# A change to a kernel

A Trainium2 kernel in raw Bass. Each change is traced through the code before it is run; then its result is given, and at the end why.

## The inputs

From the reference program:

~~~python
D_MODEL = 1024
BATCH = 1
SEQ = 512
DEPTH = 1
DEC_BATCH = 8
DEC_SEQ = 8
PAST_LEN = 1024
PAGE_SIZE = 128
N_ATT_HEADS = 16
ATT_HEAD_DIM = 64
N_KV_HEADS = 4
GQA = N_ATT_HEADS // N_KV_HEADS
ATT_WIDTH = N_ATT_HEADS * ATT_HEAD_DIM
KV_WIDTH = 2 * N_KV_HEADS * ATT_HEAD_DIM
BLK = 64
N_SEL = 16
WINDOW = 512
N_BRANCH = 3
Q_BLOCK = 128
N_BUCKETS = 32
MAX_DISTANCE = 128
SSD_HEADS = 16
SSD_HEAD_DIM = 64
SSD_INNER = SSD_HEADS * SSD_HEAD_DIM
SSD_GROUPS = 2
SSD_STATE = 128
CONV_W = 4
CONV_DIM = SSD_INNER + 2 * SSD_GROUPS * SSD_STATE
CHUNK = 128
D_MIX = ATT_WIDTH + SSD_INNER
D_FF = 2816
IN_SPLITS = (ATT_WIDTH, KV_WIDTH, KV_WIDTH, KV_WIDTH, N_BRANCH * N_ATT_HEADS, SSD_INNER, CONV_DIM, SSD_HEADS)
D_IN = ATT_WIDTH + 3 * KV_WIDTH + N_BRANCH * N_ATT_HEADS + SSD_INNER + CONV_DIM + SSD_HEADS
EPS = 1e-6
kernel_name = 'hymba_nsa_ssd_macaron_step'
~~~

The reference program's inputs, by name, type and shape:

~~~text
x_prompt: float32 [1, 512, 1024]
x_sample: float32 [8, 8, 1024]
cache_cmp_kv: float32 [1, 80, 128, 4, 2, 64]
cache_slc_kv: float32 [1, 80, 128, 4, 2, 64]
cache_win_kv: float32 [1, 8, 512, 4, 2, 64]
state_ssm: float32 [1, 8, 16, 64, 128]
state_conv: float32 [1, 8, 3, 1536]
page_table: int32 [8, 8]
rel_table: float32 [32, 16]
ffn1_pre: float32 [1, 1024]
ffn1_post: float32 [1, 1024]
ffn1_w_in: float32 [1, 1024, 5632]
ffn1_w_out: float32 [1, 2816, 1024]
mix_pre: float32 [1, 1024]
mix_post: float32 [1, 1024]
w_in: float32 [1, 1024, 5184]
w_out: float32 [1, 2048, 1024]
att_out_norm: float32 [1, 1024]
cmp_pe: float32 [1, 64, 2, 64]
w_cmp: float32 [1, 64, 2, 64, 64]
conv_w: float32 [1, 4, 1536]
conv_b: float32 [1, 1536]
dt_bias: float32 [1, 16]
a_log: float32 [1, 16]
d_skip: float32 [1, 16]
ssd_norm: float32 [1, 1024]
ffn2_pre: float32 [1, 1024]
ffn2_post: float32 [1, 1024]
ffn2_w_in: float32 [1, 1024, 5632]
ffn2_w_out: float32 [1, 2816, 1024]
~~~

## The kernel

This version passes the check below. Parts that the changes do not touch are left out, as marked.

~~~python
from contextlib import ExitStack
import numpy as np
import concourse.bass as bass
from concourse import mybir
F32 = mybir.dt.float32
I32 = mybir.dt.int32
F32R = mybir.dt.float32r
ALU = mybir.AluOpType
ACT = mybir.ActivationFunctionType
AXX = mybir.AxisListType.X
D_MODEL, SEQ, DEC_BATCH, DEC_SEQ, PAST_LEN, PAGE = 1024, 512, 8, 8, 1024, 128
N_HEADS, HD, N_KV, GQA = 16, 64, 4, 4
# ... lines 13 to 15 left out
SSD_INNER, CONV_DIM, D_MIX, D_FF, N_BRANCH = 1024, 1536, 2048, 2816, 3
# ... lines 17 to 20 left out
P = 128
NS = DEC_BATCH * DEC_SEQ
T = SEQ + NS
TILES = [(i * P, P) for i in range(SEQ // P)] + [(SEQ, NS)]
KD = D_MODEL // P
KF = D_FF // P
KC_XBC = CONV_DIM // P
PAGES = PAST_LEN // PAGE
# ... lines 29 to 66 left out
    block = (2 * (order % PAGES) + order // PAGES).astype(np.float32)
# ... lines 68 to 82 left out
class Chain:
    def __init__(self, eng, sem):
        self.eng, self.sem, self.n, self.base, self.per = eng, sem, 0, None, 0
    def link(self, ins):
        self.n += 1
        ins.then_inc(self.sem, 1)
        self.eng.wait_ge(self.sem, self.n if self.base is None else self.base + self.n)
# ... lines 90 to 97 left out
def build(nc, io, out):
    with ExitStack() as ctx:
# ... lines 100 to 119 left out
        rstd, sacc, sqr = norm_rows[:, 0, :], norm_rows[:, 1, :], norm_rows[:, 2:4, :]
# ... lines 121 to 130 left out
        def part(name, o, *dims, dt=F32):
            v = nc.alloc_sbuf_tensor_at(name, [P] + list(dims), dt, offset=arena_at + 4 * o)
            return v[tuple([slice(None)] * (len(dims) + 1))]
        PS = ctx.enter_context(nc.psum_tensor("PS", [P, 8, 512], F32))
        def at(o, *dims):
            n = int(np.prod(dims))
            assert o + n <= AW, (o, n)
            v = arena[:, o:o + n]
            if len(dims) == 1:
                return v
            names = "abcd"[:len(dims)]
            return v.rearrange("p (" + " ".join(names) + ") -> p " + " ".join(names),
                               **{c: d for c, d in zip(names[1:], dims[1:])})
# ... lines 144 to 154 left out
        class Pages:
            def __init__(self):
# ... lines 157 to 160 left out
                self.s_t, self.s_k, self.s_added, self.s_vc, self.s_ck, self.s_cross = (sem("cp_" + n) for n in ("t", "k", "added", "vc", "ck", "cross"))
# ... lines 162 to 192 left out
            def keep_values(self, dve, bank):
                dve.wait_ge(self.s_t, 1)
                dve.tensor_copy(vc_all[:, :, :].rearrange("n a (h e) -> n h a e", h=N_KV),
                                PS[0:ALL_PAGES, bank, :].rearrange("n (h a e) -> n h a e", h=N_KV, a=2)).then_inc(self.s_vc, 1)
        def setup(nrm, pages, x, ex):
# ... lines 198 to 235 left out
            ld_t, ld_s, ld_g, ld_x, s_mm, s_cv, s_bias, s_xt, s_g, s_scr, s_tab, s_fr = (
# ... lines 237 to 240 left out
            with nc.Block() as block:
# ... lines 242 to 260 left out
                def _(act):
# ... lines 262 to 285 left out
                    for c in range(2):
                        act.wait_ge(s_w[c], 64)
                        for q in range(4):
                            act.copy(weights(1 - c, c, q), weights(c, c, q)).then_inc(s_wc, 1)
                    act.wait_ge(s_xt, 10)
                    act.wait_ge(s_scr, 48)
                    for k in range(KD):
                        nrm.square(act, k)
# ... lines 294 to 297 left out
                    act.wait_ge(s_ch, 1)
                    act.mul(small[:, 2, :], small[:, 2, :], -1.0).then_inc(s_ch, 1)
                    act.wait_ge(s_ch, 2)
                    nrm.take_root(act)
# ... lines 302 to 308 stand in the diff
                        nrm.add(pool, k)
                @block.tensor
                def _(pe):
                    pe.wait_ge(s_cv, 3)
# ... lines 313 to 318 left out
                    m.then_inc(s_mm, 1)
# ... lines 320 to 327 left out
                    m.then_inc(s_mm, 1)
# ... lines 329 to 331 left out
                    for i, (t0, n) in enumerate(TILES):
                        for q in range(2):
# ... lines 334 to 340 left out
                            m.then_inc(s_mm, 1)
# ... lines 342 to 345 left out
                    pe.transpose(PS[:, 7, 64:124], gnat[0:60, 1, :], ident[0:60, 0:60]).then_inc(s_mm, 1)
# ... lines 347 to 366 left out
                def _(dve):
# ... lines 368 to 372 left out
                    dve.tensor_tensor(tab2[0:33, 1, :], tabl[0:33, :], tab2.bitcast(F32)[0:33, 0, :], ALU.subtract).then_inc(s_cv, 1)
# ... lines 374 to 376 left out
                    dve.wait_ge(s_mm, 1)
# ... lines 378 to 382 left out
                    dve.wait_ge(s_mm, 2)
# ... lines 384 to 393 left out
                    for i, (t0, n) in enumerate(TILES):
                        for q in range(2):
                            dve.wait_ge(s_mm, 3 + u)
# ... lines 397 to 399 left out
                    dve.wait_ge(s_mm, 13)
# ... lines 401 to 419 left out
                            if c == 0:
                                dve.wait_ge(ld_p[u % 4], 32 * EIGHT)
                            pages_set_out(u, c)
                    dve.wait_ge(s_out_of, 16)
# ... lines 424 to 430 stand in the diff
                n = int(np.prod(dims))
                if o is None:
                    assert n <= 3 * T
                    high = nc.alloc_sbuf_tensor_at(name + "_h", [P] + list(dims), F32R, offset=rows_at + 4 * T)
                    self.h = high[tuple([slice(None)] * (len(dims) + 1))]
                else:
                    self.h = part(name + "_h", o, *dims, dt=F32R)
                self.l = part(name + "_l", o + n if low is None else low, *dims, dt=F32R)
                self.h_f32 = self.h.bitcast(F32)
        HALF = T // 2
        def both(bank):
            return PS[:, bank:bank + 2, 0:HALF]
        def cut(row):
            return row.rearrange("p (a n) -> p a n", a=2)
        def product(pe, bank, w, wk, x, xk, start, stop):
            passes = [(w.h, x.h), (w.h, x.l), (w.l, x.h)]
            for j, (a, b) in enumerate(passes):
                for half in range(2):
                    m = pe.matmul(PS[:, bank + half, 0:HALF], a[:, wk, :], b[:, xk, half * HALF:(half + 1) * HALF],
                                  start=start and j == 0, stop=stop and j == 2)
            return m
        class Norm:
            def __init__(self, tag, src, own=None):
# ... lines 454 to 456 left out
                self.sq, self.acc, self.tot, self.root = (sem(tag + n) for n in ("_sq", "_acc", "_tot", "_root"))
# ... lines 458 to 487 left out
            def take_root(self, act, bank=6, parts=1):
                act.wait_ge(self.tot, parts)
                if self.floored:
                    act.activation(cut(rstd[:, :]), both(bank), ACT.Ln).then_inc(self.root, 1)
                else:
                    act.activation(cut(rstd[:, :]), both(bank), ACT.Ln, bias=eps_sb[:, 0:1]).then_inc(self.root, 1)
                act.wait_ge(self.root, 1)
                act.activation(rstd[:, :], rstd[:, :], ACT.Exp, scale=-0.5).then_inc(self.root, 1)
        class Tail:
# ... lines 497 to 499 left out
            def scale(self, dve, k):
                if k == 0:
                    dve.wait_ge(self.post.root, 2)
                dve.scalar_tensor_tensor(self.y[:, k, :], self.y[:, k, :], gT[:, 8 * self.gain + k:8 * self.gain + k + 1],
                                         rstd[:, :], ALU.mult, ALU.mult).then_inc(self.s_w, 1)
# ... lines 505 to 514 left out
        A_H = 16128
        A_W = A_H + KF * T
        A_EV = A_W + 7168
        A_RAW = A_EV + 3456
        A_Y = A_W + 6528
        A_XG = A_H + 5696
        A_FIRST = 13824
        A_T2 = 4 * 2304
        assert A_Y == 35328 and A_RAW + 4096 <= AW
        class Operands:
            B11, B21, T3, T1, T2, T4, B22 = range(7)
            def __init__(self, tag):
# ... lines 527 to 533 stand in the diff
                return self.all[:, k // 4:k // 4 + 6:5, 0, k % 4, :]
            def rows_h_f32(self, k):
                return self.all_f32[:, k // 4:k // 4 + 6:5, 0, k % 4, :]
            def rows_l(self, k):
                return self.all[:, k // 4:k // 4 + 6:5, 1, k % 4, :]
            def of(self, k, half):
                return self.all[:, k // 4 + 5 * half, 0, k % 4, :], self.all[:, k // 4 + 5 * half, 1, k % 4, :]
            def quarter(self, low, half):
# ... lines 542 to 548 stand in the diff
                self.wv = w_in.rearrange("(k p) n -> p k n", p=P)
            def load(self, sp, c):
                for side in range(2):
                    sp.dma_start(self.raw[c % 2][side], self.wv[:, :, c * P + side * D_FF:(c + 1) * P + side * D_FF]).then_inc(self.land[c % 2][side], 16)
            def landed(self, eng, c, side):
# ... lines 554 to 567 stand in the diff
            wS = Split(f"{tag}_ws", A_W + 5120, 2, 4, P)
            sums_R = part(f"{tag}_sr", A_W + 2048 + 1024, 2, 4, P)
            sums_S = part(f"{tag}_ss", A_W + 5120 + 1024, 2, 4, P)
            kept = [part(f"{tag}_kept{j}", A_EV + 864 * j, 3, HALF) for j in range(2)]
            part_e = [part(f"{tag}_e{j}", A_EV + 1728 + HALF * j, HALF) for j in range(2)]
            gate = [part(f"{tag}_gate{j}", A_EV + 2304 + T * j, T) for j in range(2)]
            h = part(f"{tag}_h", A_H, KF, T)
            hh, hl = part(f"{tag}_h_h", 0, KF, T, dt=F32R), part(f"{tag}_h_l", A_H, KF, T, dt=F32R)
            hh_f32 = hh.bitcast(F32)
            kp = KF // 2
            out_raw = [part(f"{tag}_out_raw0", A_RAW + 2048, kp, P), part(f"{tag}_out_raw1", A_RAW + 640, kp, P)]
            ow = [Split(f"{tag}_out_w0", None, kp, P, low=A_W), Split(f"{tag}_out_w1", A_W + 2048, kp, P, low=A_W + 5120)]
# ... lines 580 to 587 left out
            last = ahead is None
            ynat = at(9216, 5, D_MODEL)
            s_turn, s_kept, s_floor = sem(tag + "_turn"), sem(tag + "_kept"), sem(tag + "_floor")
            s_xh, s_xl, s_xg, s_sum, s_th, s_tl = (sem(f"{tag}_{n}") for n in ("xh", "xl", "xg", "xsum", "th", "tl"))
            s_hA, s_lA, s_hR, s_lR, s_hB, s_lB, s_hS, s_lS, s_r = (sem(f"{tag}_{n}") for n in ("wha", "wla", "whr", "wlr", "whb", "wlb", "whs", "wls", "wsum"))
            s_mm, s_c1, s_c7, s_c2, s_ga, s_gb, s_e, s_ha, s_hb, s_gr, s_silu, s_prod, s_hh, s_hl = (
# ... lines 594 to 601 stand in the diff
            def load_out(sp, s, m):
                sp.dma_start(out_raw[s], ov[:, s * kp:(s + 1) * kp, bass.ds(m * P, P)]).then_inc(out_land[s], 16)
            with nc.Block() as block:
                @block.sync
                def _(sp):
                    ex.load(sp, 1)
# ... lines 608 to 629 stand in the diff
                        early(sp)
                    with sp.Fori(1, KD) as m:
                        for s in range(2):
# ... lines 633 to 646 left out
                        sp.wait_ge(s_out, 16 * outs[0])
                @block.gpsimd
                def _(pool):
# ... lines 650 to 682 stand in the diff
                        xh, xl = x.block(j)
                        for k in range(KD // 2):
                            for n, (a, b) in enumerate([(wh, xh), (wh, xl), (wl, xh)]):
                                m = pe.matmul(PS[:, bank, 0:HALF], a[:, k, :], b[:, k, :], start=(start and k == 0 and n == 0),
# ... lines 687 to 729 stand in the diff
                    for k, side in ([(k, side) for k in range(KD) for side in range(2)] if tail is not None else
                                    [(k, side) for side in range(2) for k in range(KD)]):
                        if tail is not None and side == 0:
# ... lines 733 to 748 stand in the diff
                            for s in range(2):
                                pe.wait_ge(o_l[s], m + 1)
                                if s == 0 and not (known(m) and m < 2):
                                    pe.wait_ge(o_ev, m - 1)
                                for k in range(kp):
# ... lines 754 to 756 left out
                                    for n, (a, b) in enumerate([(ow[s].h, hh), (ow[s].h, hl), (ow[s].l, hh)]):
                                        for half in range(2):
                                            end = pe.matmul(PS[:, 2 * c + half, 0:HALF], a[:, k, :], b[:, q, half * HALF:(half + 1) * HALF],
                                                            start=(q == 0 and n == 0), stop=(q == KF - 1 and n == 2))
                                end.then_inc(o_mm[s], 1)
                    if last:
                        post_norm.total(pe)
                        for k in range(KD):
                            pe.wait_ge(left.s_res, k + 1)
                            if k == 3:
                                pe.wait_ge(post_norm.root, 2)
# ... lines 768 to 773 left out
                @block.scalar
                def _(act):
                    def scaled(k):
# ... lines 777 to 798 stand in the diff
                        act.copy(kept[c % 2][:, 0, :], PS[:, 4 * (c % 2), 0:HALF]).then_inc(s_c1, 1)
                    def keep_seventh(c):
                        act.wait_ge(s_mm, done(c, P7))
                        act.copy(kept[c % 2][:, 1, :], PS[:, 4 * (c % 2) + 2, 0:HALF]).then_inc(s_c7, 1)
                    def keep_second(c):
                        act.wait_ge(s_mm, done(c, P6))
                        act.copy(kept[c % 2][:, 2, :], PS[:, 4 * (c % 2), 0:HALF]).then_inc(s_c2, 1)
                    def silu(c):
                        act.wait_ge(s_gr, c + 1)
                        act.activation(gate[c % 2], gate[c % 2], ACT.Silu).then_inc(s_silu, 1)
                    def round_out(s, m):
                        act.wait_ge(out_land[s], (m + 1) * 16)
                        if known(m) and m == 0:
                            if s == 1:
                                act.wait_ge(s_mm, done(LAST, P5))
                        else:
                            act.wait_ge(o_mm[s], m)
                        act.copy(ow[s].h, out_raw[s]).then_inc(o_h[s], 1)
                    def round_h(n):
                        a, b, freed = SPREAD[n]
                        act.wait_ge(s_mm, done(LAST, freed))
# ... lines 820 to 853 stand in the diff
                            round_out(0, 0)
                        keep_seventh(c)
                        if c == LAST:
                            round_h(0)
                        keep_second(c)
                        if c < LAST:
                            round_R(c + 1)
                            round_B(c + 1)
# ... lines 862 to 865 left out
                    silu(LAST)
# ... lines 867 to 876 left out
                    if last:
                        post_norm.take_root(act)
                        for k in range(KD):
# ... lines 880 to 882 left out
                            act.copy(ynat[0:NS, 4, c0:c0 + P], PS[0:NS, b + 1, 0:P]).then_inc(s_kept, 1)
# ... lines 884 to 888 left out
                def _(dve):
                    def rest_of_rows(k):
                        dve.wait_ge(s_xh, k + 1)
                        dve.scalar_tensor_tensor(x.rows_l(k), cut(xT[:, k, :]), gain(k), x.rows_h_f32(k), ALU.mult, ALU.subtract).then_inc(s_xl, 1)
                    def first_x_sums():
                        dve.wait_ge(s_xg, KD)
                        dve.tensor_tensor(x.sums[x.T3], x.quarter(0, 1), x.quarter(1, 1), ALU.subtract).then_inc(s_sum, 1)
                        dve.tensor_tensor(x.sums[x.T1], x.quarter(0, 0), x.quarter(0, 1), ALU.subtract).then_inc(s_sum, 1)
                    def third_x_sum():
                        dve.wait_ge(s_sum, 2)
                        if tail is None:
                            dve.wait_ge(s_mm, 1)
# ... lines 901 to 939 stand in the diff
                        dve.tensor_tensor(h[:, c, 0:HALF], kept[c % 2][:, 2, :], PS[:, 4 * (c % 2) + 2, 0:HALF], ALU.subtract).then_inc(s_ha, 1)
                    def gate_second_half(c):
# ... lines 942 to 954 stand in the diff
                        if known(m) and m == 0:
                            dve.wait_ge(s_mm, done(LAST, P3 if s else P2))
                        dve.tensor_tensor(ow[s].l, out_raw[s], ow[s].h_f32, ALU.subtract).then_inc(o_l[s], 1)
                    def rest_of_h(n):
                        a, b, freed = SPREAD[n]
# ... lines 960 to 1005 stand in the diff
                        rest_of_B(c)
                        rest_of_S(c)
                        hidden(c - 1)
                        gate_first_half(c)
                        if c < LAST:
                            rest_of_A(c + 1)
                        else:
                            rest_of_out(0, 0)
                        difference(c)
                        if c == LAST:
                            rest_of_h(0)
                        up_second_half(c)
                        if c < LAST:
                            rest_of_R(c + 1)
                    rest_of_h(1)
                    up_first_half(LAST)
                    gate_second_half(LAST)
                    gate_scaled(LAST)
# ... lines 1024 to 1029 left out
                    for m in range(KD):
# ... lines 1031 to 1033 left out
                        if m == 0:
                            dve.tensor_tensor(floor, rstd[:, :], rstd[:, :], ALU.mult).then_inc(s_floor, 1)
# ... lines 1036 to 1038 left out
                        dve.tensor_copy(cut(y[:, m, :]), both(2 * (m % 2))).then_inc(o_ev, 1)
# ... lines 1040 to 1059 left out
        O_END = O_XP + KC_XBC * XP
        O_WCMP = O_Z + 5 * ATT_WIDTH + 5 * 48 + 256 + 5 * 2 * SEQ
# ... lines 1062 to 1091 left out
        def mixer_in(narrow, nrm, tail):
# ... lines 1093 to 1099 left out
            raw = [part(f"mq_raw{s}", -(-O_END // 8) * 8 + s * KD * P, KD, P) for s in range(2)]
# ... lines 1101 to 1122 left out
            s_cv, s_u, s_last, s_lt, s_row = (sem("cv_" + n) for n in ("taps", "silu", "last", "t", "row"))
            NX, NZ = KC_XBC // 2, SSD_INNER // P // 2
            s_dch, s_ach, s_sp = sem("dt_dch"), sem("dt_ach"), sem("dt_l")
            with nc.Block() as block:
                @block.sync
                def _(sp):
# ... lines 1129 to 1153 left out
                    for first, count, col in ((GQA, NX, COL_Z + SSD_INNER), (GQA + NX, NZ, COL_Z)):
                        with sp.Fori(0, count) as i:
                            for s in range(2):
                                sp.wait_ge(s_l[s], i + first)
                                sp.dma_start(raw[s], w_in[:, :, bass.ds(col + (2 * i + s) * P, P)]).then_inc(q_land[s], 16)
# ... lines 1159 to 1174 left out
                def _(pe):
# ... lines 1176 to 1192 left out
                    pe.wait_ge(nrm.root, 2)
# ... lines 1194 to 1255 left out
                def _(act):
                    def round_piece(p):
# ... lines 1258 to 1263 left out
                        act.copy(kvw[p % 2].h, kvr[p % 2] if p else narrow.first).then_inc(s_wh, 1)
                    def round_chunk(s, n, land_sem, value):
# ... lines 1266 to 1268 left out
                        act.copy(q_ws[s].h, raw[s]).then_inc(s_h[s], 1)
# ... lines 1270 to 1272 left out
                    for k in range(KD):
                        act.wait_ge(tail.s_res, k + 1)
# ... lines 1275 to 1279 left out
                    act.copy(rtok[:, 0:4], PS[:, 5, 0:4]).then_inc(s_rtc, 1)
                    act.copy(rtok[0:NS, 4:5], PS[0:NS, 5, 4:5]).then_inc(s_rtc, 1)
# ... lines 1282 to 1287 left out
                    def keep_samples(p, u):
                        act.wait_ge(mm, u + 1)
                        act.activation(nat[0:NS, p // 2, 4, 0:WP], PS[0:NS, u % 4, 0:WP], ACT.Copy, scale=rtok[0:NS, 4:5])
                        act.copy(nat[0:NS, p // 2, 4, WP:2 * WP], PS[64:64 + NS, u % 4, 0:WP]).then_inc(ev, 1)
# ... lines 1292 to 1308 left out
                    def silu(k):
                        act.wait_ge(s_cv, 8 * (k // 2) + 7 + k % 2)
                        act.wait_ge(s_last, 2 * (k // 2) + 2)
                        c = cv[k % 2]
                        act.activation(uT[:, k, 0:SEQ], c[:, 0:SEQ], ACT.Silu)
                        act.activation(uT[:, k, SEQ:T].rearrange("p (b t) -> p b t", t=DEC_SEQ),
                                       c[:, XP_S:XP].rearrange("p (b r) -> p b r", r=XP_RUN)[:, :, 0:DEC_SEQ],
                                       ACT.Silu).then_inc(s_u, 1)
# ... lines 1317 to 1335 left out
                def _(dve):
                    def rest_of_x(k):
                        dve.wait_ge(s_xh, k + 1)
                        dve.scalar_tensor_tensor(xh.l[:, k, :], xT[:, k, :], gain(k), xh.h_f32[:, k, :], ALU.mult, ALU.subtract).then_inc(s_xl, 1)
                    def rest_of_piece(p):
                        dve.wait_ge(s_wh, p + 1)
                        dve.tensor_tensor(kvw[p % 2].l, kvr[p % 2] if p else narrow.first, kvw[p % 2].h_f32, ALU.subtract).then_inc(s_wl, 1)
# ... lines 1343 to 1352 left out
                    dve.wait_ge(tail.s_res, KD)
# ... lines 1354 to 1356 left out
                    dve.wait_ge(nrm.root, 2)
                    dve.tensor_tensor(gates[0:64, 0:EARLY], PS[0:64, 6, 0:EARLY], rstd[0:64, 0:EARLY], ALU.mult).then_inc(s_ev2, 1)
                    dve.tensor_tensor(gates[64:P, EARLY:T], PS[64:P, 7, 0:T - EARLY], rstd[64:P, EARLY:T], ALU.mult).then_inc(s_ev2, 1)
# ... lines 1360 to 1904 left out
        SLOTS = 3
# ... lines 1906 to 1920 left out
        def attend_prompt():
# ... lines 1922 to 1935 left out
            raw = at(O_WCMP + 2 * HD * HD - 1024, 2, P)
# ... lines 1937 to 1959 left out
            BS, BT, BO, BK = 0, 3, 5, 7
# ... lines 1961 to 1977 left out
            with nc.Block() as block:
# ... lines 1979 to 2270 left out
                def _(dve):
# ... lines 2272 to 2294 left out
                    def finish(G):
                        kv, br, i = groups[G]
                        gates = sg[:, i, 12 * kv:12 * kv + 12].rearrange("p (g r) -> p r g", r=3)[:, 1 + br, :]
                        sums = PS[:, BO + G % 2, 0:GQA * (HD + 1)].rearrange("p (g n) -> p g n", g=GQA)
# ... lines 2299 to 2355 left out
                    def shares():
# ... lines 2357 to 2361 left out
                        gate = mx[:, 1, :].rearrange("p (i h) -> p i h", i=4)
# ... lines 2363 to 2387 left out
                    dve.tensor_copy(raw[:, 0, :], PS[:, BT, 0:P]).then_inc(C["raw"], 1)
# ... lines 2389 to 2436 left out
        def attend_sample():
# ... lines 2438 to 2484 left out
            with nc.Block() as block:
                @block.sync
                def _(sp):
# ... lines 2488 to 2494 left out
                    pages = pages_of(sp, 2, 0, PAGES)
# ... lines 2496 to 2498 left out
                    for b in range(DEC_BATCH):
                        if b + SLOTS < DEC_BATCH:
                            pages = pages_of(sp, b + SLOTS, 0, PAGES)
# ... lines 2502 to 2784 left out
        def mixer_out(ahead):
# ... lines 2786 to 2788 left out
            raw, land, wv, order = mo_first.raw, mo_first.land, mo_first.wv, mo_first.order
# ... lines 2790 to 2797 left out
            nrm = Norm("mo_post", y)
            tail = Tail("mo", y, GMPOST, nrm)
# ... lines 2800 to 2931 left out
        pages = Pages()
        rows = Operands("f1")
        setup(f1_norm, pages, rows, f1_weights)
        tail = ffn("f1", f1_weights, io["ffn1_w_out"].rearrange("a k n -> (a k) n"), G1PRE, G1POST, f1_norm, rows, pages=pages, beside=copies,
# ... lines 2936 to 2944 left out
        tail = mixer_out(f2_weights.load_first)
# ... lines 2946 to 2955 left out
def kernel(**inputs):
# ... lines 2957 to 2966 left out
    for name, a in arrays.items():
        io[name[3:]] = nc.dram_tensor(name, a.shape, _mybir.dt.from_np(a.dtype), kind="ExternalInput").ap()
# ... lines 2969 to 2972 left out
~~~

## The check

Each version is built for the chip and then run in the instruction-level simulator with its race detector on. The run must end, and the outputs must be finite and agree with the reference within bounds. A version can fail by a data race, a semaphore race, a deadlock, NaN or inf, wrong values, a read of memory that it has not written, or a refusal by the build. The simulator fills memory that was never written with NaN and refuses most reads of bytes that still belong to an earlier tile. The race detector takes semaphore waits and drains, with what follows from them, as order. Queue order serves between TensorE's matmuls and transposes, except in the row-tile case below; on another engine it does not order a compute instruction's write after an earlier compute instruction's read, whatever the distance. It also counts as data races, when nothing orders them, two engines on one PSUM bank and 32-partition quadrant, reads included; two matmuls from different row tiles of one tiling mode into one bank and quadrant; and two Pool instructions in which different Q7 cores both read or both write the same 16 partitions, the cores being counted from each operand's start partition. A wait on an engine's compute instruction covers its earlier compute instructions. Most reads of SBUF or PSUM bytes last written under another tensor's name are refused, padding included.

## Change 1, to the kernel above

~~~diff
--- before.py
+++ after.py
@@ -302,7 +302,7 @@
                     act.wait_ge(s_out_of, 16)
                     for k in range(KD):
                         act.activation(x.rows_h(k), cut(xT[:, k, :]), ACT.Copy, scale=gain(k)).then_inc(s_xh, 1)
-                    ex.round_first(act, 0)
+                    ex.round_whole(act, 0, 0)
                 @block.gpsimd
                 def _(pool):
                     for k in range(1, KD):
@@ -424,7 +424,7 @@
                     for k in range(KD):
                         dve.wait_ge(s_xh, k + 1)
                         dve.scalar_tensor_tensor(x.rows_l(k), cut(xT[:, k, :]), gain(k), x.rows_h_f32(k), ALU.mult, ALU.subtract).then_inc(s_xl, 1)
-                    ex.rest_of_first(dve, 0)
+                    ex.rest_of_whole(dve, 0, 0)
                     pages.cross(dve, 0, LOTS)
         class Split:
             def __init__(self, name, o, *dims, low=None):
@@ -527,7 +527,7 @@
                 self.all = part(f"{tag}_x", 0, 7, 2, KD // 2, HALF, dt=F32R)
                 self.all_f32 = self.all.bitcast(F32)
                 self.sums = [part(f"{tag}_xs{j}", 2304 * j + 1152, KD // 2, HALF) for j in range(7)]
-                self.xg = at(A_XG, KD, T)
+                self.xg = part(f"{tag}_xg", A_XG, KD, T)
             def block(self, j):
                 return self.all[:, j, 0, :, :], self.all[:, j, 1, :, :]
             def rows_h(self, k):
@@ -542,7 +542,8 @@
                 return self.xg[:, 4 * low:4 * low + 4, HALF * half:HALF * half + HALF]
         class Expansion:
             def __init__(self, tag, w_in, first_at):
-                self.w0 = [Split(f"{tag}_w0g", first_at, KD, P), Split(f"{tag}_w0u", A_EV, KD, P)]
+                self.whole = [[Split(f"{tag}_w0g", first_at, KD, P), Split(f"{tag}_w0u", A_EV, KD, P)],
+                              [Split(f"{tag}_w1g", A_H + 2 * T, KD, P), Split(f"{tag}_w1u", A_H + 2 * T + 2048, KD, P)]]
                 self.s_w0h, self.s_w0l = ([sem(f"{tag}_w0{n}{side}") for side in range(2)] for n in ("h", "l"))
                 self.raw = [[part(f"{tag}_raw{c}{side}", A_RAW + 2048 * (1 - c) + 1024 * side, KD, P) for side in range(2)] for c in range(2)]
                 self.land = [[sem(f"{tag}_land{c}{side}") for side in range(2)] for c in range(2)]
@@ -554,14 +555,14 @@
                 eng.wait_ge(self.land[c % 2][side], 16 * (c // 2 + 1))
             def load_first(self, sp):
                 self.load(sp, 0)
-            def round_first(self, act, side):
-                self.landed(act, 0, side)
-                act.copy(self.w0[side].h, self.raw[0][side]).then_inc(self.s_w0h[side], 1)
-            def rest_of_first(self, dve, side):
-                dve.wait_ge(self.s_w0h[side], 1)
-                dve.tensor_tensor(self.w0[side].l, self.raw[0][side], self.w0[side].h_f32, ALU.subtract).then_inc(self.s_w0l[side], 1)
+            def round_whole(self, act, c, side):
+                self.landed(act, c, side)
+                act.copy(self.whole[c][side].h, self.raw[c][side]).then_inc(self.s_w0h[side], 1)
+            def rest_of_whole(self, dve, c, side):
+                dve.wait_ge(self.s_w0h[side], c + 1)
+                dve.tensor_tensor(self.whole[c][side].l, self.raw[c][side], self.whole[c][side].h_f32, ALU.subtract).then_inc(self.s_w0l[side], 1)
         def ffn(tag, ex, w_out, pre, post, nrm, x, tail=None, pages=None, beside=None, ahead=None, early=None):
-            raw, w0, s_w0l = ex.raw, ex.w0, ex.s_w0l
+            raw, whole, s_w0l = ex.raw, ex.whole, ex.s_w0l
             wA = Split(f"{tag}_wa", A_W, KD, P)
             wR = Split(f"{tag}_wr", A_W + 2048, 2, 4, P)
             wB = Split(f"{tag}_wb", A_W + 4096, 4, P)
@@ -594,8 +595,11 @@
                 sem(f"{tag}_{n}") for n in ("mm", "c1", "c7", "c2", "ga", "gb", "e", "ha", "hb", "gr", "silu", "prod", "hh", "hl"))
             gain = lambda k: gT[:, 8 * pre + k:8 * pre + k + 1]
             P1, P2, P7, P5, P6, Q4, P3 = range(1, 8)
+            WHOLE = 2
             def done(c, n=P3):
-                return 2 + 7 * (c - 1) + n if c else 2
+                return 2 * WHOLE + 7 * (c - WHOLE) + n if c >= WHOLE else 2 * c + 2
+            def nth(c):
+                return c - WHOLE + 1
             LAST = KF - 1
             SPREAD = [(0, 4, P1), (4, 8, P2), (8, 12, P7), (12, 16, P5), (16, 20, P6), (20, 21, Q4), (21, 22, Q4)]
             chunk_of = {k: n for n, (a, b, _) in enumerate(SPREAD) for k in range(a, b)}
@@ -608,22 +612,22 @@
                     if pages is not None:
                         pages.spread_keys(sp)
                     for c in range(2, KF):
-                        if c == 2:
+                        if c < 2 + WHOLE:
                             for side in range(2):
-                                sp.wait_ge(s_w0l[side], 1)
+                                sp.wait_ge(s_w0l[side], c - 1)
                         else:
-                            sp.wait_ge(s_lA, c - 2)
-                            sp.wait_ge(s_lB, c - 2)
-                            sp.wait_ge(s_r, 4 * (c - 2))
+                            sp.wait_ge(s_lA, nth(c - 2))
+                            sp.wait_ge(s_lB, nth(c - 2))
+                            sp.wait_ge(s_r, 4 * nth(c - 2))
                         ex.load(sp, c)
                         if beside is not None and c < 2 + 2 * KD:
                             beside(sp, (c - 2) // 2, c % 2)
                     if pages is not None:
                         sp.wait_ge(pages.s_k, 64)
                     for s in range(2):
-                        sp.wait_ge(s_lA, LAST - 1 + s)
-                        sp.wait_ge(s_lB, LAST - 1 + s)
-                        sp.wait_ge(s_r, 4 * (LAST - 1 + s))
+                        sp.wait_ge(s_lA, nth(LAST - 1 + s))
+                        sp.wait_ge(s_lB, nth(LAST - 1 + s))
+                        sp.wait_ge(s_r, 4 * nth(LAST - 1 + s))
                         load_out(sp, s, 0)
                     if early is not None:
                         sp.wait_ge(s_mm, done(LAST))
@@ -650,33 +654,31 @@
                     def first_sums(c):
                         ex.landed(pool, c, 0)
                         ex.landed(pool, c, 1)
-                        if c > 1:
+                        if c > WHOLE:
                             pool.wait_ge(s_mm, done(c - 1, P7))
                         pool.tensor_tensor(sums_R[:, 1, :, :], raw[c % 2][0][:, 0:4, :], raw[c % 2][1][:, 0:4, :], ALU.add).then_inc(s_r, 1)
-                        if c > 1:
+                        if c > WHOLE:
                             pool.wait_ge(s_mm, done(c - 1, P5))
                         pool.tensor_tensor(sums_R[:, 0, :, :], raw[c % 2][1][:, 0:4, :], raw[c % 2][1][:, 4:8, :], ALU.add).then_inc(s_r, 1)
                     def second_sums(c):
-                        pool.wait_ge(s_r, 4 * c - 2)
-                        if c > 1:
+                        pool.wait_ge(s_r, 4 * nth(c) - 2)
+                        if c > WHOLE:
                             pool.wait_ge(s_mm, done(c - 1, P6))
                         pool.tensor_tensor(sums_S[:, 0, :, :], sums_R[:, 0, :, :], raw[c % 2][0][:, 0:4, :], ALU.add).then_inc(s_r, 1)
-                        pool.wait_ge(s_r, 4 * c - 1)
-                        if c > 1:
+                        pool.wait_ge(s_r, 4 * nth(c) - 1)
+                        if c > WHOLE:
                             pool.wait_ge(s_mm, done(c - 1, P3))
                         pool.tensor_tensor(sums_S[:, 1, :, :], sums_S[:, 0, :, :], raw[c % 2][0][:, 4:8, :], ALU.add).then_inc(s_r, 1)
-                    first_sums(1)
-                    second_sums(1)
-                    for c in range(2, KF):
+                    for c in range(WHOLE, KF):
                         first_sums(c)
                         second_sums(c)
                 @block.tensor
                 def _(pe):
-                    def both_sides(k, side):
-                        w = w0[side]
+                    def both_sides(c, k, side):
+                        w = whole[c][side]
                         for n, (a, e) in enumerate([(w.h, 0), (w.h, 1), (w.l, 0)]):
                             for half in range(2):
-                                m = pe.matmul(PS[:, 2 * side + half, 0:HALF], a[:, k, :], x.of(k, half)[e],
+                                m = pe.matmul(PS[:, 4 * c + 2 * side + half, 0:HALF], a[:, k, :], x.of(k, half)[e],
                                               start=(k == 0 and n == 0), stop=(k == KD - 1 and n == 2))
                         return m
                     def quarter(bank, wh, wl, j, start):
@@ -687,43 +689,41 @@
                                               stop=(k == KD // 2 - 1 and n == 2), skip_group_check=True)
                         m.then_inc(s_mm, 1)
                     def pair(c):
-                        b = 4 * (c % 2)
-                        pe.wait_ge(s_lA, c)
-                        if c > 2:
-                            pe.wait_ge(s_hb, c - 2)
-                        elif c == 2:
-                            pe.wait_ge(s_gr, 1)
+                        b, n = 4 * (c % 2), nth(c)
+                        fresh = c < 2 + WHOLE
+                        pe.wait_ge(s_lA, n)
+                        if fresh:
+                            pe.wait_ge(s_gr, c - 1)
+                        else:
+                            pe.wait_ge(s_hb, n - 2)
                         quarter(b, wA.h[:, 0:4, :], wA.l[:, 0:4, :], x.B11, True)
-                        if c > 2:
-                            pe.wait_ge(s_ga, c - 2)
+                        if not fresh:
+                            pe.wait_ge(s_ga, n - 2)
                         quarter(b + 1, wA.h[:, 4:8, :], wA.l[:, 4:8, :], x.B21, True)
-                        pe.wait_ge(s_lR, c)
-                        if c == 1:
-                            pe.wait_ge(nrm.root, 1)
+                        pe.wait_ge(s_lR, n)
+                        if fresh:
+                            pe.wait_ge(s_prod, c - 1)
+                        else:
+                            pe.wait_ge(s_ha, n - 2)
+                        if n == 1:
                             pe.wait_ge(s_tl, 1)
-                        elif c == 2:
-                            pe.wait_ge(s_prod, 1)
-                        else:
-                            pe.wait_ge(s_ha, c - 2)
                         quarter(b + 2, wR.h[:, 1, :, :], wR.l[:, 1, :, :], x.T3, True)
-                        if c == 1:
+                        if n == 1:
                             pe.wait_ge(s_tl, 2)
-                            if pages is not None:
-                                pe.wait_ge(pages.s_vc, 1)
-                        elif c > 2:
-                            pe.wait_ge(s_gb, c - 2)
+                        if not fresh:
+                            pe.wait_ge(s_gb, n - 2)
                         quarter(b + 3, wR.h[:, 0, :, :], wR.l[:, 0, :, :], x.T1, True)
-                        pe.wait_ge(s_lS, c)
-                        pe.wait_ge(s_c1, c)
-                        if c == 1:
+                        pe.wait_ge(s_lS, n)
+                        pe.wait_ge(s_c1, n)
+                        if n == 1:
                             pe.wait_ge(s_tl, 3)
                         quarter(b, wS.h[:, 0, :, :], wS.l[:, 0, :, :], x.T2, False)
-                        pe.wait_ge(s_lB, c)
-                        pe.wait_ge(s_c7, c)
-                        if c == 1:
+                        pe.wait_ge(s_lB, n)
+                        pe.wait_ge(s_c7, n)
+                        if n == 1:
                             pe.wait_ge(s_tl, 4)
                         quarter(b + 2, wB.h[:, :, :], wB.l[:, :, :], x.T4, False)
-                        pe.wait_ge(s_e, c)
+                        pe.wait_ge(s_e, n)
                         quarter(b + 3, wS.h[:, 1, :, :], wS.l[:, 1, :, :], x.B22, False)
                     if tail is not None:
                         tail.post.total(pe)
@@ -733,16 +733,25 @@
                             pe.wait_ge(s_xl, k + 1)
                         if k == 0:
                             pe.wait_ge(s_w0l[side], 1)
-                        m = both_sides(k, side)
+                        m = both_sides(0, k, side)
                         if k == KD - 1:
                             m.then_inc(s_mm, 1)
                         if tail is not None and side == 1:
                             nrm.total_part(pe, k, 6)
                     if pages is not None:
                         pages.turn_values(pe, 7)
-                    for c in range(1, KF):
+                    for side in range(2):
+                        pe.wait_ge(s_w0l[side], 2)
+                        if side == 1:
+                            pe.wait_ge(nrm.root, 1)
+                            if pages is not None:
+                                pe.wait_ge(pages.s_vc, 1)
+                        for k in range(KD):
+                            m = both_sides(1, k, side)
+                        m.then_inc(s_mm, 1)
+                    for c in range(WHOLE, KF):
                         pair(c)
-                    pe.wait_ge(s_gb, LAST - 1)
+                    pe.wait_ge(s_gb, nth(LAST) - 1)
                     for i in turns(pe, True, KD // 2):
                         for c in range(2):
                             m = 2 * i + c
@@ -777,22 +786,24 @@
                         act.activation(x.xg[:, k, :], xT[:, k, :], ACT.Copy, scale=gain(k)).then_inc(s_xg, 1)
                     def round_x(n, j):
                         act.wait_ge(s_sum, n)
-                        act.copy(x.block(j)[0], x.sums[j]).then_inc(s_th, 1)
+                        if j == x.T4:
+                            act.wait_ge(s_mm, done(1))
+                        act.copy(x.block(j)[0], x.quarter(1, 0) if j == x.T4 else x.sums[j]).then_inc(s_th, 1)
                     def round_A(c):
                         ex.landed(act, c, 0)
-                        if c > 1:
+                        if c > WHOLE:
                             act.wait_ge(s_mm, done(c - 1, P2))
                         act.copy(wA.h, raw[c % 2][0]).then_inc(s_hA, 1)
                     def round_B(c):
                         ex.landed(act, c, 1)
-                        if c > 1:
+                        if c > WHOLE:
                             act.wait_ge(s_mm, done(c - 1, Q4))
                         act.copy(wB.h, raw[c % 2][1][:, 4:8, :]).then_inc(s_hB, 1)
                     def round_R(c):
-                        act.wait_ge(s_r, 4 * c - 2)
+                        act.wait_ge(s_r, 4 * nth(c) - 2)
                         act.copy(wR.h, sums_R).then_inc(s_hR, 1)
                     def round_S(c):
-                        act.wait_ge(s_r, 4 * c)
+                        act.wait_ge(s_r, 4 * nth(c))
                         act.copy(wS.h, sums_S).then_inc(s_hS, 1)
                     def keep_first(c):
                         act.wait_ge(s_mm, done(c, P1))
@@ -820,34 +831,37 @@
                         act.wait_ge(s_prod, b)
                         act.copy(hh[:, a:b, :], h[:, a:b, :]).then_inc(s_hh, 1)
                     if tail is not None:
-                        ex.round_first(act, 0)
+                        ex.round_whole(act, 0, 0)
                         tail.post.prime(act, 1)
                         tail.post.take_root(act)
-                    ex.round_first(act, 1)
+                    ex.round_whole(act, 0, 1)
                     for k in range(KD):
                         if tail is not None:
                             act.wait_ge(tail.s_res, k + 1)
                             act.activation(x.rows_h(k), cut(xT[:, k, :]), ACT.Copy, scale=gain(k)).then_inc(s_xh, 1)
                             nrm.square_alone(act, k)
                         scaled(k)
+                        if k in (3, 6):
+                            ex.round_whole(act, 1, k // 6)
                     if tail is not None:
                         nrm.prime(act, 2)
-                    round_A(1)
-                    round_R(1)
-                    if tail is not None:
                         nrm.take_root(act, 6, KD)
+                    round_A(WHOLE)
                     round_x(1, x.T3)
                     round_x(2, x.T1)
-                    round_B(1)
+                    round_R(WHOLE)
+                    silu(0)
                     round_x(3, x.T2)
-                    round_S(1)
-                    for c in range(1, KF):
-                        if c > 1:
+                    round_B(WHOLE)
+                    round_S(WHOLE)
+                    silu(1)
+                    for c in range(WHOLE, KF):
+                        if c > WHOLE:
                             round_S(c)
-                        silu(c - 1)
+                            silu(c - 1)
+                        else:
+                            round_x(4, x.T4)
                         keep_first(c)
-                        if c == 1:
-                            round_x(4, x.T4)
                         if c < LAST:
                             round_A(c + 1)
                         else:
@@ -901,39 +915,39 @@
                         dve.tensor_tensor(x.sums[x.T2], x.sums[x.T3], x.quarter(0, 0), ALU.subtract).then_inc(s_sum, 1)
                     def last_x_sum():
                         dve.wait_ge(s_sum, 3)
-                        dve.wait_ge(s_mm, done(0))
-                        dve.tensor_tensor(x.sums[x.T4], x.sums[x.T2], x.quarter(1, 0), ALU.add).then_inc(s_sum, 1)
+                        dve.tensor_tensor(x.quarter(1, 0), x.sums[x.T2], x.quarter(1, 0), ALU.add).then_inc(s_sum, 1)
                     def rest_of_x(n, j):
                         dve.wait_ge(s_th, n)
                         if j == x.T3:
                             dve.wait_ge(s_sum, 3)
                         if j == x.T2:
                             dve.wait_ge(s_sum, 4)
-                        dve.tensor_tensor(x.block(j)[1], x.sums[j], x.block(j)[0].bitcast(F32), ALU.subtract).then_inc(s_tl, 1)
+                        dve.tensor_tensor(x.block(j)[1], x.quarter(1, 0) if j == x.T4 else x.sums[j],
+                                          x.block(j)[0].bitcast(F32), ALU.subtract).then_inc(s_tl, 1)
                     def rest_of_A(c):
-                        dve.wait_ge(s_hA, c)
+                        dve.wait_ge(s_hA, nth(c))
                         dve.tensor_tensor(wA.l, raw[c % 2][0], wA.h_f32, ALU.subtract).then_inc(s_lA, 1)
                     def rest_of_B(c):
-                        dve.wait_ge(s_hB, c)
+                        dve.wait_ge(s_hB, nth(c))
                         dve.tensor_tensor(wB.l, raw[c % 2][1][:, 4:8, :], wB.h_f32, ALU.subtract).then_inc(s_lB, 1)
                     def rest_of_R(c):
-                        dve.wait_ge(s_hR, c)
-                        dve.wait_ge(s_r, 4 * c - 1)
+                        dve.wait_ge(s_hR, nth(c))
+                        dve.wait_ge(s_r, 4 * nth(c) - 1)
                         dve.tensor_tensor(wR.l, sums_R, wR.h_f32, ALU.subtract).then_inc(s_lR, 1)
                     def rest_of_S(c):
-                        dve.wait_ge(s_hS, c)
+                        dve.wait_ge(s_hS, nth(c))
                         dve.tensor_tensor(wS.l, sums_S, wS.h_f32, ALU.subtract).then_inc(s_lS, 1)
                     def gate_first_half(c):
-                        dve.wait_ge(s_c1, c)
+                        dve.wait_ge(s_c1, nth(c))
                         dve.wait_ge(s_mm, done(c, P2))
                         dve.tensor_tensor(gate[c % 2][:, 0:HALF], kept[c % 2][:, 0, :], PS[:, 4 * (c % 2) + 1, 0:HALF], ALU.add).then_inc(s_ga, 1)
                     def difference(c):
-                        dve.wait_ge(s_c7, c)
+                        dve.wait_ge(s_c7, nth(c))
                         dve.wait_ge(s_mm, done(c, P5))
                         dve.tensor_tensor(part_e[c % 2], PS[:, 4 * (c % 2) + 3, 0:HALF], kept[c % 2][:, 1, :], ALU.subtract).then_inc(s_e, 1)
                     def up_second_half(c):
-                        dve.wait_ge(s_e, c)
-                        dve.wait_ge(s_c2, c)
+                        dve.wait_ge(s_e, nth(c))
+                        dve.wait_ge(s_c2, nth(c))
                         dve.tensor_tensor(h[:, c, HALF:T], part_e[c % 2], PS[:, 4 * (c % 2), 0:HALF], ALU.add).then_inc(s_hb, 1)
                     def up_first_half(c):
                         dve.wait_ge(s_mm, done(c, Q4))
@@ -942,13 +956,13 @@
                         dve.wait_ge(s_mm, done(c, P3))
                         dve.tensor_tensor(gate[c % 2][:, HALF:T], kept[c % 2][:, 2, :], PS[:, 4 * (c % 2) + 3, 0:HALF], ALU.add).then_inc(s_gb, 1)
                     def gate_scaled(c):
-                        dve.wait_ge(s_ga, c)
-                        dve.wait_ge(s_gb, c)
+                        dve.wait_ge(s_ga, nth(c))
+                        dve.wait_ge(s_gb, nth(c))
                         dve.tensor_tensor(gate[c % 2], gate[c % 2], rstd[:, :], ALU.mult).then_inc(s_gr, 1)
                     def hidden(c):
                         dve.wait_ge(s_silu, c + 1)
-                        dve.wait_ge(s_ha, c)
-                        dve.wait_ge(s_hb, c)
+                        dve.wait_ge(s_ha, nth(c))
+                        dve.wait_ge(s_hb, nth(c))
                         dve.tensor_tensor(h[:, c, :], h[:, c, :], gate[c % 2], ALU.mult).then_inc(s_prod, 1)
                     def rest_of_out(s, m):
                         dve.wait_ge(o_h[s], m + 1)
@@ -960,46 +974,56 @@
                         dve.wait_ge(s_hh, n + 1)
                         dve.tensor_tensor(hl[:, a:b, :], h[:, a:b, :], hh_f32[:, a:b, :], ALU.subtract).then_inc(s_hl, 1)
                     if tail is None:
-                        ex.rest_of_first(dve, 1)
+                        ex.rest_of_whole(dve, 0, 1)
                     else:
-                        ex.rest_of_first(dve, 0)
+                        ex.rest_of_whole(dve, 0, 0)
                         tail.scale(dve, 0)
                         for k in range(KD):
                             tail.add(dve, k)
                             if k == 0:
-                                ex.rest_of_first(dve, 1)
+                                ex.rest_of_whole(dve, 0, 1)
                                 rest_of_rows(0)
                             if k + 1 < KD:
                                 tail.scale(dve, k + 1)
                             if k:
                                 rest_of_rows(k)
+                            if k == 4:
+                                ex.rest_of_whole(dve, 1, 0)
                     if pages is not None:
                         pages.add(dve)
-                    rest_of_A(1)
+                        ex.rest_of_whole(dve, 1, 0)
+                    ex.rest_of_whole(dve, 1, 1)
+                    def gate_whole(c):
+                        dve.wait_ge(nrm.root, 2)
+                        dve.wait_ge(s_mm, 2 * c + 1)
+                        dve.tensor_tensor(cut(gate[c]), both(4 * c), cut(rstd[:, :]), ALU.mult).then_inc(s_gr, 1)
+                    def hidden_whole(c):
+                        dve.wait_ge(s_silu, c + 1)
+                        dve.wait_ge(s_mm, 2 * c + 2)
+                        dve.scalar_tensor_tensor(cut(h[:, c, :]), cut(gate[c]), -1.0, both(4 * c + 2), ALU.mult, ALU.mult).then_inc(s_prod, 1)
                     first_x_sums()
-                    rest_of_R(1)
+                    if pages is not None:
+                        pages.keep_values(dve, 7)
                     third_x_sum()
                     rest_of_x(1, x.T3)
-                    if pages is not None:
-                        pages.keep_values(dve, 7)
+                    gate_whole(0)
+                    last_x_sum()
+                    rest_of_A(WHOLE)
                     rest_of_x(2, x.T1)
-                    last_x_sum()
-                    rest_of_B(1)
-                    rest_of_S(1)
-                    dve.wait_ge(nrm.root, 2)
-                    for side in range(2):
-                        dve.wait_ge(s_mm, side + 1)
-                    dve.tensor_tensor(cut(gate[0]), both(0), cut(rstd[:, :]), ALU.mult).then_inc(s_gr, 1)
+                    rest_of_R(WHOLE)
+                    hidden_whole(0)
                     rest_of_x(3, x.T2)
-                    dve.wait_ge(s_silu, 1)
-                    dve.scalar_tensor_tensor(cut(h[:, 0, :]), cut(gate[0]), -1.0, both(2), ALU.mult, ALU.mult).then_inc(s_prod, 1)
-                    gate_first_half(1)
+                    gate_whole(1)
+                    rest_of_B(WHOLE)
+                    rest_of_S(WHOLE)
+                    hidden_whole(1)
                     rest_of_x(4, x.T4)
-                    rest_of_A(2)
-                    difference(1)
-                    up_second_half(1)
-                    rest_of_R(2)
-                    for c in range(2, KF):
+                    gate_first_half(WHOLE)
+                    rest_of_A(WHOLE + 1)
+                    difference(WHOLE)
+                    up_second_half(WHOLE)
+                    rest_of_R(WHOLE + 1)
+                    for c in range(WHOLE + 1, KF):
                         up_first_half(c - 1)
                         gate_second_half(c - 1)
                         gate_scaled(c - 1)
~~~

### Trace

1. Hunks in order.
   - Setup, ACT and DVE: `round_first`/`rest_of_first` become `round_whole(…,0,0)`/`rest_of_whole(…,0,0)`.
   - `xg` gets its own name at the same offset.
   - `Expansion` gains `whole[1]` (`w1g`, `w1u`); semaphores `s_w0h`, `s_w0l` now count to 2 per side.
   - `done` is recounted and `nth` is new.
   - SP: load and output-load waits are renumbered.
   - Pool: sums begin at chunk 2.
   - PE: `both_sides` takes c, chunk 1 goes whole into banks 4-7, `pair` is renumbered, and the `nrm.root` and `s_vc` waits move.
   - ACT: two extra roundings inside the k loop, T4 rounded out of `xg`, new opening order.
   - DVE: T4 sum in place in `xg`, new `gate_whole`/`hidden_whole`, new opening order.

2. Addresses, in 4-byte words.
   - A_H=16128, A_W=28800, A_EV=35968, A_RAW=39424. `x.all` is 7·2304=16128 words, so 0..16128.
   - `xg` is 21824..26432. `w1g` is 17280..19328 and `w1u` is 19328..21376, below `xg`. h rows 0 and 1 are 16128..17280, so `hidden_whole` touches neither.
   - h row 2 starts at 17280 and first gets data in `up_second_half(2)`, behind `s_mm` past 4, after every read of `whole[1]`.
   - `w0u` is 35968..38016 and gates start at 38272, so `gate_whole(0)` is clear of it.
   - What Pages, the mixer's `y` and the second ffn's `first_at` occupy is left out. Whether one of them is live in 17280..21376 cannot be read here.

3. Counts. `done(0)`=2, `done(1)`=4, `done(2,P1)`=5, `done(2)`=11, `done(21)`=144. PE increments are 2 + 2 + 7·20 = 144. `nth(2)`=1 and `nth(21)`=20. `pe.wait_ge(s_gb, nth(LAST) - 1)` is 19, which is chunk 20, the last user of banks 0-3. The output phase writes `2 * c + half`, banks 0-3. These agree.

4. Raw slots. Load 2 into `raw[0]` waits for `s_w0l` at 1 on both sides; load 3 into `raw[1]` waits for 2. The DVE remainder is the last reader of each, and it waited for ACT's copy. Load 4 waits for `s_lA` 1, `s_lB` 1, `s_r` 4, all of chunk 2. Pool's `first_sums(2)` waits for land values of 32. No early overwrite.

5. Can chunk 1 collide in PSUM?
   - Side 0 writes banks 4,5 and side 1 writes 6,7. The root sums sit in 6,7, where ACT's `Ln` reads them; `pe.wait_ge(nrm.root, 1)` precedes side 1.
   - The value transposes use bank 7, and DVE's `keep_values` is followed by `s_vc`, also awaited there.
   - `gate_whole(0)` reads 0,1 after `s_mm` 1, when PE is on 2,3 or 4-7. `gate_whole(1)` reads 4,5 at 3.
   - `pair(2)` enters bank 0 behind `s_gr` 1 and bank 2 behind `s_prod` 1; `pair(3)` uses 2 and 2. `pair(4)` uses `s_hb`, `s_ga`, `s_ha`, `s_gb` at 1, chunk 2's reads. Each bank is handed over by a wait.

6. T4. `last_x_sum` writes `xg[:,4:8,0:288]` over itself after `s_sum` 3, which covers T2's write. No other sum reads that quarter. `round_x(4)` waits for `s_sum` 4 and `done(1)`=4 before writing block 5, which `of(k,1)` for k<4 used in both whole chunks. `rest_of_x(4)` waits for `s_th` 4 and writes the low half, so PE's reads are covered through ACT. The values remain T2 + q(1,0), under the name `_xg` throughout.

7. The other in-place remainders. `rest_of_x(1)` waits for `s_sum` 3, as T2's sum read T3. `rest_of_x(3)` waits for `s_sum` 4, as `last_x_sum` read T2. In the first ffn T2's write waits for `s_mm` 1. If `w0g` lies at A_T2 (9216..11264), PE is done with it by then, and ACT's write to block 4 follows `s_sum` 3.

8. Gate reuse on DVE, where queue order does not put a write after a read. `hidden_whole(0)` reads `gate[0]`; `gate_first_half(2)` writes it. PE's P1 and P2 wait for `s_lA` 1 and `s_gr` 1, both set before `hidden_whole(0)`, so does `s_c1` fail to cover the read? Between them `hidden_whole(1)` waits for `s_silu` 2. `silu(1)` waits for `s_gr` 2, set by `gate_whole(1)`, issued after `hidden_whole(0)`, so that read is covered. For `gate[1]`, P3 of chunk 2 waited for `s_e` 1, set after `hidden_whole(1)`, and chunk 3's P1 follows it.

9. Deadlock, first ffn.
   - DVE: remainder 0/1, `pages.add`, both chunk 1 remainders, x sums, `keep_values`, T2's sum, then T3 needing `s_th` 1.
   - ACT: k loop with roundings after k=3 (side 0) and k=6 (side 1), `round_A(2)` needing load 2, then T3. Load 2 needs step 4's values and, ahead of them on SP, the wait in `pages.spread_keys`, met by DVE's `pages.add`.
   - Then `gate_whole(0)` needs `s_mm` 1; `rest_of_A` needs `s_hA` 1; `rest_of_R` needs `s_hR` 1 and `s_r` 3, from Pool without PE. `silu(0)` needs `s_gr` 1, already set. `rest_of_x(3)` needs `round_x(3)`, after `silu(0)`.
   - `gate_whole(1)` needs `s_mm` 3. ACT does `round_B`, `round_S` before `silu(1)`, and DVE issues `gate_whole(1)` before their remainders. No cycle.
   - `round_x(4)` needs `s_mm` 4, which needs `s_vc`, issued early. `keep_first(2)` follows, needing `s_lA` 1 and `s_gr` 1. Then `rest_of_A(3)` needs ACT's `round_A(3)` and load 3. The chain advances.

10. Second ffn. ACT rounds chunk 1 side 0 after k=3; DVE takes its remainder after `rest_of_rows(4)`, itself behind `s_xh` 5, set after that rounding. Side 1 is rounded at k=6 and taken after the loop. ACT's `take_root(6, KD)` needs all partial totals, which PE issues in the chunk 0 loop before waiting for root. Free of a cycle.

11. Steady trip c=3. Pool `first_sums(3)` waits for `done(2,P7)`=7 and `done(2,P5)`=8; ACT `round_R(3)` waits for `s_r` 6; DVE `rest_of_R(3)` for 7. `hidden(2)` waits for `s_silu` 3, `s_ha` 1, `s_hb` 1. Last trip c=21: `rest_of_S` waits for `s_hS` 20, and ACT has made 20. These fit.

12. Values and legality. `hidden_whole(1)` has the same -1.0 as chunk 0. The operand shapes are [P,2,288] on each side, with one PSUM tensor input per DVE instruction and writes to SBUF. `start`/`stop` for chunk 1 open and close one group per bank.

13. Forecast. Every counted wait, bank handover and buffer reuse in the printed lines closes. The riskiest new access is ACT's write of `whole[1]` at 17280..21376 while page work or the mixer's tail still runs. Against xg and h it closes by `A_H + 2 * T + 2048` ending below A_XG and by PE's `s_mm`; against unprinted tenants it stays open. The riskiest reuse, `gate[0]`, closes by `s_silu` 2. A pass is expected, with a data race on that region the main alternative.

Verdict before the run: it passes the check (chance of passing: 71 in 100).

### Result

The version passed the check. It also gave the right result on a Trainium2 chip.

## Why change 1 passed

A near version deadlocked:

~~~text
DeadlockException: Deadlock detected!
simulate(): machine quiescent with 10 timeline(s) still parked — deadlock:
  Core 0: DVE waits for an instruction of its own.
  The program has branches, so an instruction said to be still to come may never run.
  Core 0: DVE is stuck at I-5121 (TensorTensor, kernel.py:924): f1_xsum (Sem194) is 3 and must be >= 4. DVE I-5131 (TensorTensor, kernel.py:917) would add 1, but comes 6 instructions after this wait, on the same engine.
[cut]
~~~

From that version to this one:

~~~diff
--- before.py
+++ after.py
@@ -528,5 +528,5 @@
                 self.all_f32 = self.all.bitcast(F32)
                 self.sums = [part(f"{tag}_xs{j}", 2304 * j + 1152, KD // 2, HALF) for j in range(7)]
-                self.xg = at(A_XG, KD, T)
+                self.xg = part(f"{tag}_xg", A_XG, KD, T)
             def block(self, j):
                 return self.all[:, j, 0, :, :], self.all[:, j, 1, :, :]
@@ -787,5 +787,7 @@
                     def round_x(n, j):
                         act.wait_ge(s_sum, n)
-                        act.copy(x.block(j)[0], x.sums[j]).then_inc(s_th, 1)
+                        if j == x.T4:
+                            act.wait_ge(s_mm, done(1))
+                        act.copy(x.block(j)[0], x.quarter(1, 0) if j == x.T4 else x.sums[j]).then_inc(s_th, 1)
                     def round_A(c):
                         ex.landed(act, c, 0)
@@ -914,6 +916,5 @@
                     def last_x_sum():
                         dve.wait_ge(s_sum, 3)
-                        dve.wait_ge(s_mm, done(1))
-                        dve.tensor_tensor(x.sums[x.T4], x.sums[x.T2], x.quarter(1, 0), ALU.add).then_inc(s_sum, 1)
+                        dve.tensor_tensor(x.quarter(1, 0), x.sums[x.T2], x.quarter(1, 0), ALU.add).then_inc(s_sum, 1)
                     def rest_of_x(n, j):
                         dve.wait_ge(s_th, n)
@@ -922,5 +923,6 @@
                         if j == x.T2:
                             dve.wait_ge(s_sum, 4)
-                        dve.tensor_tensor(x.block(j)[1], x.sums[j], x.block(j)[0].bitcast(F32), ALU.subtract).then_inc(s_tl, 1)
+                        dve.tensor_tensor(x.block(j)[1], x.quarter(1, 0) if j == x.T4 else x.sums[j],
+                                          x.block(j)[0].bitcast(F32), ALU.subtract).then_inc(s_tl, 1)
                     def rest_of_A(c):
                         dve.wait_ge(s_hA, nth(c))
@@ -1006,4 +1008,5 @@
                     rest_of_x(1, x.T3)
                     gate_whole(0)
+                    last_x_sum()
                     rest_of_A(WHOLE)
                     rest_of_x(2, x.T1)
@@ -1014,5 +1017,4 @@
                     rest_of_B(WHOLE)
                     rest_of_S(WHOLE)
-                    last_x_sum()
                     hidden_whole(1)
                     rest_of_x(4, x.T4)
~~~

The easiest place to break is the DVE opening. `rest_of_x(3, x.T2)` overwrites `sums[x.T2]`, which `last_x_sum` reads, so it waits `dve.wait_ge(s_sum, 4)`. DVE alone supplies `s_sum`: two increments from `first_x_sums`, one from `third_x_sum`, the fourth from `last_x_sum`. The rule, from the code and the message, is that an engine cannot pass a wait whose increment it issues later.

Here `last_x_sum()` stands after `gate_whole(0)`, ahead of `rest_of_x(3, x.T2)`. In the near version it stood after `rest_of_S(WHOLE)`. DVE stopped at I-5121 with `f1_xsum` at 3, while I-5131, on the same engine, would have made it 4.

The other edits let the sum run early without stalling DVE. Its old target, `sums[x.T4]`, lies in block 5, which `of(k, 1)` for k below 4 feeds to both whole chunks; hence the old `dve.wait_ge(s_mm, done(1))`. The sum now stays in `x.quarter(1, 0)`, and ACT's `round_x` takes the wait for `done(1)` before it writes block 5. Moving the call with its old wait would likely also have finished, since PE's chunk 1 needs nothing that DVE issues after that point; not run.

The trace in hindsight. The forecast was right. Step 7 holds the deciding dependency: "`rest_of_x(3)` waits for `s_sum` 4". Step 9, the deadlock walk, leaves `last_x_sum` out of its DVE order and says only that `rest_of_x(3)` "needs `round_x(3)`, after `silu(0)`", so the point where the near version hung was never closed by position. Step 6 explains the move to `xg` and the wait for 4 correctly. The recounts hold: `done(2,P1)` 5, `done(21)` 144, `nth(21)` 20, `w1u` ending at 21376 below 21824. Step 7 guessed at `first_at`, and steps 2 and 13 left open what unprinted tenants hold in 17280..21376; the passing check settles those for the simulator, and the correct chip result shows no harm in that run.

To carry over. When a change reorders one engine's opening sequence, list for each semaphore that the engine both raises and awaits the position of the increment that meets each wait, and confirm that it is issued earlier. When a scratch target moves to free such an increment, check that the old wait moved to whichever instruction now writes the guarded bytes first.
